# A change to a kernel

A Trainium2 kernel in raw Bass. Each change is traced through the code before it is run; then its result is given, and at the end why.

## The inputs

From the reference program:

~~~python
D_MODEL = 1024
BATCH = 1
SEQ = 512
DEPTH = 2
N_MIXERS = 2
N_SSD_LAYERS = (DEPTH + 1) // 2
N_ATTN_LAYERS = DEPTH // 2
SSD_EXPAND = 2
SSD_D_INNER = SSD_EXPAND * D_MODEL
SSD_HEADDIM = 64
SSD_HEADS = SSD_D_INNER // SSD_HEADDIM
SSD_D_STATE = 128
SSD_GROUPS = 8
SSD_HPG = SSD_HEADS // SSD_GROUPS
SSD_CONV = 5
SSD_CHUNK = 128
SSD_GN = SSD_GROUPS * SSD_D_STATE
SSD_CONV_DIM = SSD_D_INNER + 2 * SSD_GN
SSD_IN_DIM = SSD_D_INNER + SSD_CONV_DIM + 2 * SSD_HEADS
ATTN_HEADS = 8
ATTN_HEAD_DIM = 64
ATTN_V_HEAD = 2 * ATTN_HEAD_DIM
ATTN_QK_DIM = ATTN_HEADS * 2 * ATTN_HEAD_DIM
ATTN_V_DIM = ATTN_HEADS * ATTN_V_HEAD
ATTN_IN_DIM = 2 * ATTN_QK_DIM + 2 * ATTN_V_DIM
Q_BLOCK = 128
REL_BUCKETS = 32
REL_MAX_DIST = 128
RMS_EPS = 1e-6
kernel_name = "bidir_hybrid_ssd_diffattn_trunk"
_drawn_inputs = setup_inputs
def setup_inputs(seed: int = 0) -> dict:
    key = jax.random.key(seed)
    ks = jax.random.split(key, 20)
    f32 = jnp.float32
    nrm = lambda k, shape, scale: jax.random.normal(k, shape, f32) * scale
    NS, NA = N_SSD_LAYERS, N_ATTN_LAYERS
    x = jax.random.normal(ks[0], (BATCH, SEQ, D_MODEL), f32)
    norm_w = 1.0 + nrm(ks[1], (DEPTH, D_MODEL), 0.1)
    ssd_w_in = nrm(ks[2], (NS, D_MODEL, SSD_IN_DIM), D_MODEL ** -0.5)
    ssd_conv_w = nrm(ks[3], (NS, SSD_CONV, SSD_CONV_DIM), SSD_CONV ** -0.5)
    ssd_conv_b = nrm(ks[4], (NS, SSD_CONV_DIM), 0.02)
    dt0 = jnp.exp(jax.random.uniform(ks[5], (NS, 2, SSD_HEADS), f32)
                  * (math.log(0.1) - math.log(0.001)) + math.log(0.001))
    ssd_dt_bias = dt0 + jnp.log(-jnp.expm1(-dt0))
    ssd_a_log = jnp.log(jax.random.uniform(ks[6], (NS, 2, SSD_HEADS), f32, 1.0, 16.0))
    ssd_d = 1.0 + nrm(ks[7], (NS, SSD_HEADS), 0.1)
    ssd_norm_w = 1.0 + nrm(ks[8], (NS, SSD_D_INNER), 0.1)
    ssd_w_out = nrm(ks[9], (NS, SSD_D_INNER, D_MODEL), SSD_D_INNER ** -0.5)
    attn_w_in = nrm(ks[10], (NA, D_MODEL, ATTN_IN_DIM), D_MODEL ** -0.5)
    attn_q_norm = 1.0 + nrm(ks[11], (NA, ATTN_HEAD_DIM), 0.1)
    attn_k_norm = 1.0 + nrm(ks[12], (NA, ATTN_HEAD_DIM), 0.1)
    attn_lambda = nrm(ks[13], (NA, 4, ATTN_HEAD_DIM), 0.1)
    attn_subln = 1.0 + nrm(ks[14], (NA, ATTN_V_HEAD), 0.1)
    attn_w_out = nrm(ks[15], (NA, ATTN_V_DIM, D_MODEL), ATTN_V_DIM ** -0.5)
    rel_bias = nrm(ks[16], (REL_BUCKETS, ATTN_HEADS), 0.5)
    return {"x": x, "norm_w": norm_w,
            "ssd_w_in": ssd_w_in, "ssd_conv_w": ssd_conv_w, "ssd_conv_b": ssd_conv_b,
            "ssd_dt_bias": ssd_dt_bias, "ssd_a_log": ssd_a_log, "ssd_d": ssd_d,
            "ssd_norm_w": ssd_norm_w, "ssd_w_out": ssd_w_out,
            "attn_w_in": attn_w_in, "attn_q_norm": attn_q_norm, "attn_k_norm": attn_k_norm,
            "attn_lambda": attn_lambda, "attn_subln": attn_subln, "attn_w_out": attn_w_out,
            "rel_bias": rel_bias}
def setup_inputs(seed=0):
    import zlib
    import numpy as np
    out = dict(_drawn_inputs(seed))
    spreads = {}
    factors = {'attn_q_norm': 3.129, 'attn_k_norm': 3.475, 'attn_lambda': 8.0}
    for name, (base, spread) in spreads.items():
        noise = np.random.default_rng([zlib.crc32(name.encode()), seed]).standard_normal(out[name].shape)
        drawn = base * np.exp(spread * noise) if base else spread * noise
        out[name] = __import__('jax').numpy.asarray(drawn.astype(out[name].dtype))
    for name, factor in factors.items():
        out[name] = (out[name] * factor).astype(out[name].dtype)
    return out
~~~

## The kernel

This version passes the check below. Parts that the changes do not touch are left out, as marked.

~~~python
import math
from contextlib import ExitStack
from typing import NamedTuple
import numpy as np
import concourse.bass as bass
from concourse import mybir
F32 = mybir.dt.float32
F32R = mybir.dt.float32r
ALU = mybir.AluOpType
ACT = mybir.ActivationFunctionType
AXX = mybir.AxisListType.X
ds = bass.ds
P = 128
L = 512
NC = L // P
D = 1024
KT = D // P
EPS = 1e-6
RING = 4
AHEAD = 3
HEADS, HD, N = 32, 64, 128
GROUPS = 8
HPG = HEADS // GROUPS
GW = HPG * HD
DI = HEADS * HD
COL_X, COL_B, COL_C, COL_DT = DI, 2 * DI, 2 * DI + GROUPS * N, 2 * DI + 2 * GROUPS * N
TAPS = 5
CT = (DI + 2 * GROUPS * N) // P
GT = DI // P
SLOTS = 6
UNITS_SSD = GROUPS * SLOTS
# ... lines 32 to 35 left out
U_O1 = UNITS_SSD
U_AT = U_O1 + UNITS_O1
U_O2 = U_AT + AH * UPH
U_END = U_O2 + 2 * (AH // 2)
O2_UNITS = ((0, 0), (0, 1), (0, 2), (1, 0), (1, 1), (1, 2), (0, 3), (1, 3))
# ... lines 41 to 48 stand in the diff
    per: int
    c: int
# ... lines 51 to 77 left out
def build(nc, x, norm_w, ssd_w_in, ssd_conv_w, ssd_conv_b, ssd_dt_bias, ssd_a_log, ssd_d,
# ... lines 79 to 81 left out
    with stack:
        def sb(name, shape, dt=F32, where=stack):
            return where.enter_context(nc.sbuf_tensor(name, shape, dt))
        def sem(name):
            return stack.enter_context(nc.semaphore(name))
# ... lines 87 to 91 left out
        par = sb("par", [P, PC_END])
        ident = sb("ident", [P, P])
        upto = sb("upto", [P, P])
        from_ = sb("from_", [P, P])
        ones = sb("ones", [P, P])
        expo = sb("expo", [P, 16])
        small = sb("small", [P, 64])
        ssd = ExitStack()
        gT = sb("gT", [P, GT, L], F32, ssd)
        rows = sb("rows", [P, 2 * HPG, L], F32, ssd)
# ... lines 102 to 119 stand in the diff
        dec2 = sb("dec2", [P, 2, 2, HEADS], F32, ssd)
        bias64 = sb("bias64", [P, 2, 2 * HEADS], F32, ssd)
        ssd.close()
        att = ExitStack()
        oT_hi = sb("oT_hi", [P, AH, L], F32R, att)
# ... lines 125 to 148 left out
        bank = [stack.enter_context(nc.psum_tensor(f"bank{i}", [P, L], F32)) for i in range(8)]
        acs_rows = nc.dram_tensor("acs_rows", (2 * HEADS, L), F32).ap()
        bias_rows = nc.dram_tensor("bias_rows", (AH, 2 * L), F32).ap()
        x_in = [sem(f"x_in{i}") for i in range(NC)]
        par_in, par_in_p, bc_in, dtw_in, rel_in = sem("par_in"), sem("par_in_p"), sem("bc_in"), sem("dtw_in"), sem("rel_in")
        consts, par_fix, par_t, par_done = sem("consts"), sem("par_fix"), sem("par_t"), sem("par_done")
        ss_done, ms_done, rstd_done, hn_nat = sem("ss_done"), sem("ms_done"), sem("rstd_done"), sem("hn_nat")
        hn_t, hn_hi_done, hn_done = sem("hn_t"), sem("hn_hi_done"), sem("hn_done")
        dtw_hi, dtw_lo, dt_mm = sem("dtw_hi"), sem("dtw_lo"), sem("dt_mm")
        dt_sb, dt_t = sem("dt_sb"), sem("dt_t")
        sp_v, sp_a = sem("sp_v"), sem("sp_a")
        acs_mm, acs_sb, acs_t, rows_sb, rows_out = (sem("acs_mm"), sem("acs_sb"), sem("acs_t"),
                                                    sem("rows_sb"), sem("rows_out"))
        bias_f, bias_out = sem("bias_f"), sem("bias_out")
# ... lines 163 to 175 stand in the diff
        h_ss, h_ms, h_rstd, hT_done, hT_hi, hT_lo = (
            sem("h_ss"), sem("h_ms"), sem("h_rstd"), sem("hT_done"), sem("hT_hi"), sem("hT_lo"))
        bias_in = [sem(f"bias_in{i}") for i in range(2)]
        qkvz_in, qk_sqd, qk_ms, qk_rs, qk_ready, tqk_done, qk_hi, qk_lo = (
            sem("qkvz_in"), sem("qk_sqd"), sem("qk_ms"), sem("qk_rs"), sem("qk_ready"), sem("tqk_done"),
            sem("qk_hi"), sem("qk_lo"))
        v_hi_done, v_lo_done, ztan_done, zsub_done, gate_done = (
            sem("v_hi_done"), sem("v_lo_done"), sem("ztan_done"), sem("zsub_done"), sem("gate_done"))
        s_done, smax, e_done, a_done, t_done, at_hi, at_lo, pv_done = (
            sem("s_done"), sem("smax"), sem("e_done"), sem("a_done"), sem("t_done"), sem("at_hi"),
            sem("at_lo"), sem("pv_done"))
        o_copied, o_back = sem("o_copied"), sem("o_back")
        o_in, o_sqd, o_ms, o_rs, og_done, ot_done, ot_hi, ot_lo = (
            sem("o_in"), sem("o_sqd"), sem("o_ms"), sem("o_rs"), sem("og_done"), sem("ot_done"),
# ... lines 190 to 192 left out
        class Own:
# ... lines 194 to 199 left out
            def enter(self, m, per):
                self.first, self.per, self.off = self.n, per, m * per
            def leave(self, trips):
                assert self.n - self.first == self.per, self.n - self.first
                self.n, self.off = self.first + trips * self.per, 0
# ... lines 205 to 213 left out
        stage = x_nat[:, :, :].rearrange("p c w -> p (c w)")
        xs = rows[:, :, :].rearrange("p a b -> p (a b)").rearrange("p (c n) -> p c n", c=NC)
        gT_flat = gT[:, :, :].rearrange("p t n -> p (t n)")
        junk = [gT_flat[:, c * D:(c + 1) * D] for c in range(NC)]
        cw = ssd_conv_w[0].rearrange("k (t c) -> (k t) c", c=P)
# ... lines 219 to 226 stand in the diff
        relb = x_dec[0:AH, 0, 0, 0:BUCKETS]
# ... lines 228 to 233 left out
        def by_block(b):
            return b[:, :].rearrange("p (c n) -> p c n", c=NC)
        def by_dir(t):
            return t[:, :, :, :].rearrange("p c d n -> p c (d n)")
        def pair(k):
# ... lines 239 to 246 stand in the diff
        oT_lo_flat = oT_lo[:, :, :].rearrange("p t n -> p (t n)")
        def after(eng, s, n):
            if not (isinstance(n, int) and n <= 0):
                eng.wait_ge(s, n)
        def load_rows(queue, g):
# ... lines 252 to 254 left out
            for d in range(2):
                src = acs_rows[ds(g * HPG + d * HEADS, HPG), :]
                queue.dma_start(rows[:, d * HPG:(d + 1) * HPG, :], src.partition_broadcast(P))\
                    .then_inc(rows_in, 16)
# ... lines 259 to 336 left out
        def _(pool):
            own = Own(pool, own_p)
            for dst, src in par_rows[3:]:
                pool.dma_start(dst, src).then_inc(par_in_p, 16)
# ... lines 341 to 343 left out
            nc.gpsimd.memset(from_[:, :], 1.0)
            own(nc.gpsimd.memset(ident[:, :], 0.0))
            nc.gpsimd.affine_select(out=ident[:, :], in_=ident[:, :], compare_op=ALU.not_equal, fill=1.0,
                                    base=0, pattern=[[-1, P]], channel_multiplier=1).then_inc(consts, 1)
            nc.gpsimd.affine_select(out=upto[:, :], in_=upto[:, :], compare_op=ALU.is_ge, fill=0.0,
# ... lines 349 to 360 stand in the diff
            pool.wait_ge(ms_done, 1)
            power(small[:, 8:12], small[:, 4:8], NC).then_inc(rstd_done, 1)
# ... lines 363 to 377 left out
            def scale_x_dec(g):
                for d in range(2):
                    pool.wait_ge(x_nat_in, g * 3 + 2)
                    after(pool, st_done, g * 3)
                    c0 = d
                    nc.gpsimd.tensor_tensor(
                        x_dec[:, d, :, :].rearrange("p c (r n) -> p c r n", r=HPG),
# ... lines 385 to 407 stand in the diff
                    if slot == 0 and last_g:
                        scale_x_dec(GROUPS - 1)
# ... lines 410 to 437 stand in the diff
            power(small[:, 36:40], small[:, 32:36], NC).then_inc(h_rstd, 1)
            def head_norm_squares(a):
                pool.wait_ge(qkvz_in, a * NC + NC)
                nc.gpsimd.tensor_tensor(qk_sq[:, :, :], qkvz[:, :, 0:2 * SEG], qkvz[:, :, 0:2 * SEG],
                                        ALU.mult).then_inc(qk_sqd, 1)
# ... lines 443 to 488 left out
        def _(act):
            own = Own(act, own_a)
# ... lines 491 to 514 left out
            for k in range(KT):
                act.wait_ge(hn_t, k + 1)
                nc.scalar.activation(hn_hi[:, k, :], bank[k][:, :], ACT.Copy,
                                     scale=par[:, PC_N0 + k:PC_N0 + k + 1]).then_inc(hn_hi_done, 1)
# ... lines 519 to 522 left out
            nc.scalar.activation(flat(dtb), flat(dtb), ACT.Exp, scale=-1.0).then_inc(sp_a, 1)
            act.wait_ge(sp_v, 2)
            nc.scalar.activation(flat(eacs), flat(xdw), ACT.Ln).then_inc(sp_a, 1)
            def evacuate(m, half, slot):
                u = ssd_unit(m, half, slot)
# ... lines 528 to 550 stand in the diff
                    after(act, yt_done, g * 2)
                    for i in range(2):
                        act.wait_ge(tr_done, g * 4 + i + 1)
                        nc.scalar.copy(x_nat[:, 2 * i:2 * i + 2, :].rearrange("p c w -> p (c w)"),
                                       bank[2 + i][:, :]).then_inc(x_nat_in, 1)
# ... lines 556 to 561 stand in the diff
                    exps(g, r)
            def copy_b(g):
                act.wait_ge(tr_done, g * 4 + 3)
                after(act, st_done, g * 3)
# ... lines 566 to 573 stand in the diff
                        ins = nc.scalar.activation(part, part, ACT.Exp, bias=da[:, c, d, ds(g * HPG + r, 1)])
                ins.then_inc(exp_done, 1)
            def next_hi(k):
                act.wait_ge(hT_done, k + 1)
                nc.scalar.activation(hn_hi[:, k, :], bank[k][:, :], ACT.Copy,
                                     scale=par[:, PC_N1 + k:PC_N1 + k + 1]).then_inc(hT_hi, 1)
            def gated_hi(t):
# ... lines 581 to 590 stand in the diff
                                     scale=par[:, PC_NS + t:PC_NS + t + 1]).then_inc(gs_hi, 1)
            def ssd_iteration(m, half, slots=range(SLOTS), scan=True):
                last_g = isinstance(m, int) and m * 2 + half == GROUPS - 1
                for slot in range(SLOTS):
                    if slot == 1 and last_g:
                        copy_b(GROUPS - 1)
                    if slot in slots:
                        split_hi(ssd_unit(m, half, slot).plus(AHEAD))
                        evacuate(m, half, slot)
                    if scan and slot == 5 and slot in slots:
                        exps(m * 2 + 1 + half, 0)
# ... lines 602 to 611 stand in the diff
                        load_rows(act, m * 2 + 1 + half)
                    if scan and slot == 5 and slot in slots:
                        exps(m * 2 + 1 + half, 1)
            ssd_iteration(-1, 1, range(2, 4), scan=False)
# ... lines 616 to 623 left out
            nc.scalar.copy(tmp[0:2 * HEADS, :], bank[5][0:2 * HEADS, :]).then_inc(rows_sb, 1)
# ... lines 625 to 627 left out
            act.dma_start(bias_rows[:, 0:2 * L - 1], f_rows[:, 0:2 * L - 1]).then_inc(bias_out, 16)
# ... lines 629 to 633 left out
                ssd_iteration(m, 1)
# ... lines 635 to 640 stand in the diff
                if n == 12:
# ... lines 642 to 644 left out
            for i in range(2 * NC):
# ... lines 646 to 649 left out
                nc.scalar.activation(ex[:, 0, :], h[:, c, hf * 512:hf * 512 + 512], ACT.Square,
                                     accum_out=small[:, 20 + i:21 + i]).then_inc(h_ss, 1)
# ... lines 652 to 667 left out
            def stage_ops(m, half, s, has):
# ... lines 669 to 710 left out
                if s == 7 and has(0):
# ... lines 712 to 715 left out
                    for c in range(NC):
                        nc.scalar.activation(qkvz[:, c, :], bank[c][:, :], ACT.Copy,
                                             scale=small[:, 36 + c:37 + c]).then_inc(qkvz_in, 1)
# ... lines 719 to 739 left out
        def _(dve):
            own = Own(dve, own_v)
# ... lines 742 to 766 left out
            V.scalar_tensor_tensor(flat(dtb), flat(dta), -1.0, flat(dta), ALU.mult, ALU.max).then_inc(sp_v, 1)
            dve.wait_ge(sp_a, 2)
            V.tensor_scalar(flat(xdw), flat(dtb), 1.0, None, ALU.add).then_inc(sp_v, 1)
# ... lines 770 to 775 left out
            own(V.scalar_tensor_tensor(flat(dt_), flat(dta), 0.0, flat(eacs), ALU.max, ALU.add))
            V.scalar_tensor_tensor(by_dir(da), by_dir(dt_), -1.0,
                                   bias64[:, 1, :].unsqueeze(1).to_broadcast([P, NC, 2 * HEADS]),
                                   ALU.mult, ALU.mult).then_inc(sp_v, 1)
            V.tensor_scalar(flat(dtb), flat(dt_), 1.0e-37, None, ALU.max).then_inc(sp_v, 1)
# ... lines 781 to 791 stand in the diff
                    else:
                        own(ins)
            def silu(m, half, slot):
                u = ssd_unit(m, half, slot)
# ... lines 796 to 828 stand in the diff
                            prev[:, k, :, :].rearrange("p d (r n) -> p d r n", r=HPG),
                            dec2[:, k, :, ds(g * HPG, HPG)].unsqueeze(3).to_broadcast([P, 2, HPG, HD]),
                            ALU.mult))
                        dve.wait_ge(st_done, g * 3 + k + 2)
# ... lines 833 to 835 left out
                    ins.then_inc(prev_done, 1)
                last_g = isinstance(g, int) and g == GROUPS - 1
                if slot == 3 or slot == 4 and last_g:
                    for c in (range(NC) if not last_g else range(2) if slot == 3 else range(2, NC)):
                        d0, d1 = (1 if c == 0 else 0), (1 if c == NC - 1 else 2)
                        if c == 0:
                            dve.wait_ge(prev_done, g + 1)
                        else:
                            dve.wait_ge(y_done, g * NC + c)
                        dve.wait_ge(off_done, g * NC + c + 1)
                        dve.wait_ge(diag_done, g * 2 + c // 2 + 1)
# ... lines 847 to 853 left out
                        if d1 - d0 == 2:
                            own(ins)
                            ins = V.tensor_tensor(x_nat[:, c, :], x_nat[:, c, :], tmp[:, GW:2 * GW], ALU.add)
                        ins.then_inc(y_done, 1)
                if slot == 5:
# ... lines 859 to 868 stand in the diff
                V.scalar_tensor_tensor(lo, gT[:, t, :], par[:, PC_NS + t:PC_NS + t + 1], f32(hi),
                                       ALU.mult, ALU.subtract).then_inc(gs_done, 1)
            def ssd_iteration(m, half, slots=range(SLOTS), scan=True):
                for slot in range(SLOTS):
                    last_g = isinstance(m, int) and m * 2 + half == GROUPS - 1
                    if slot == 1 and last_g:
                        gated_lo(0)
                        gated_lo(1)
# ... lines 877 to 896 stand in the diff
            dve.wait_ge(acs_mm, 1)
# ... lines 898 to 903 left out
            V.tensor_tensor(flat(xdw), flat(dt_), flat(dta), ALU.mult)
            V.tensor_tensor(flat(da), flat(dtb), flat(acs), ALU.subtract)
            for k in range(2):
                V.tensor_copy(dec2[:, k, 0, :], etot[:, 1 + k, 0, :])
# ... lines 908 to 918 stand in the diff
                ssd_iteration(m, 1)
            own.leave(2)
            ssd_iteration(3, 0)
            ssd_iteration(3, 1, range(2))
# ... lines 923 to 929 stand in the diff
                V.scalar_tensor_tensor(hn_lo[:, k, :], bank[k][:, :], par[:, PC_N1 + k:PC_N1 + k + 1],
                                       f32(hn_hi[:, k, :]), ALU.mult, ALU.subtract).then_inc(hT_lo, 1)
            dve.wait_ge(rstdy, 1)
            dve.wait_ge(xres_in, 16 * NC)
            for hf in range(2):
                dve.wait_ge(unit_done, U_O1 + (hf + 1) * UNITS_O1 // 2)
                for c in range(NC):
                    part = h[:, c, hf * 512:hf * 512 + 512]
                    V.scalar_tensor_tensor(part, bank[4 * hf + c][:, :], small[:, 16 + c:17 + c], part,
                                           ALU.mult, ALU.add).then_inc(h_half, 1)
# ... lines 940 to 1076 left out
        def _(pe):
# ... lines 1078 to 1091 left out
            T.transpose(bank[7][:, P:P + 112], stage[0:112, P:2 * P], ident[0:112, 0:112]).then_inc(par_t, 1)
# ... lines 1093 to 1099 left out
            for k in range(KT):
                pe.wait_ge(hn_done, max(k, 2) + 1)
                w = tuple(t[:, 3, k * 2 * HEADS:(k + 1) * 2 * HEADS] for t in (w_hi, w_lo))
                ins = product(bank[2][0:2 * HEADS, :], w, (hn_hi[:, k, :], hn_lo[:, k, :]), k == 0, k == KT - 1)
            ins.then_inc(dt_mm, 1)
# ... lines 1105 to 1111 stand in the diff
                ins.then_inc(unit_done, 1)
            def scan_ops(g, slot, half):
                last_g = isinstance(g, int) and g == GROUPS - 1
                if slot == 0:
                    pe.wait_ge(silu_done, g * SLOTS + 2)
                    after(pe, y_done, g * NC)
                    for i in range(2):
# ... lines 1119 to 1122 left out
                        ins.then_inc(tr_done, 1)
                if slot == 1:
# ... lines 1125 to 1127 left out
                    pe.wait_ge(silu_done, g * SLOTS + 4)
                    for c in range(NC):
                        ins = T.transpose(bank[4][:, c * P:(c + 1) * P], BT[:, c * P:(c + 1) * P], ident[:, :])
                    ins.then_inc(tr_done, 1)
# ... lines 1132 to 1134 left out
                    ins.then_inc(tr_done, 1)
# ... lines 1136 to 1144 stand in the diff
                                           start=True, stop=True)
                        ins.then_inc(st_done, 1)
                if slot == 3:
# ... lines 1148 to 1155 stand in the diff
                                           x_nat[:, c, r * HD:(r + 1) * HD], start=True, stop=True)
                        if c % 2:
                            ins.then_inc(diag_done, 1)
                if slot == 3 or slot == 4 and last_g:
                    pe.wait_ge(prev_done, g + 1)
                    for c in (range(NC) if not last_g else range(2) if slot == 3 else range(2, NC)):
                        if slot == 4:
                            pe.wait_ge(y_done, g * NC + c - 1)
# ... lines 1164 to 1169 left out
                if slot == 5:
                    pe.wait_ge(y_done, g * NC + NC)
                    for j in range(2):
# ... lines 1173 to 1175 left out
                        ins.then_inc(yt_done, 1)
# ... lines 1177 to 1185 left out
            def gated(k, c):
                return col(hn, k, c) if k < KT else col((oT_hi, oT_lo), k - KT, c)
            def out_unit(n):
# ... lines 1189 to 1195 stand in the diff
                out_half(u, 4 * hf, kp, kp == UNITS_O1 // 2 - 1, ready=gs_done if hf == 0 else None)
            def next_t(k):
# ... lines 1198 to 1200 left out
            def ssd_iteration(m, half, slots=range(SLOTS), scan=True):
                beside = isinstance(m, int) and m * 2 + half == GROUPS - 1
# ... lines 1203 to 1214 stand in the diff
                                  ident[0:2 * HEADS, 0:2 * HEADS])
            ins.then_inc(dt_t, 1)
            ssd_iteration(-1, 1, range(2, 4), scan=False)
# ... lines 1218 to 1233 left out
            ssd_iteration(3, 0)
            ssd_iteration(3, 1, range(2))
# ... lines 1236 to 1242 stand in the diff
                    ins.then_inc(ssq_mm, 1)
                if n == 12:
# ... lines 1245 to 1397 left out
~~~

## The check

Each version is built for the chip and then run in the instruction-level simulator with its race detector on. The run must end, and the outputs must be finite and agree with the reference within bounds. A version can fail by a data race, a semaphore race, a deadlock, NaN or inf, wrong values, a read of memory that it has not written, or a refusal by the build. The simulator fills memory that was never written with NaN and refuses most reads of bytes that still belong to an earlier tile.

## Change 1, to the kernel above

~~~diff
--- before.py
+++ after.py
@@ -41,8 +41,9 @@
 LAM_INIT = 0.8 - 0.6 * math.exp(-0.3 * 1)
 BUCKETS, MAX_DIST = 32, 128
 BW = 2 * L - P
-PC_W, PC_B, PC_N0, PC_N1, PC_NS, PC_D = 0, TAPS * CT, TAPS * CT + CT, TAPS * CT + CT + KT, \
-    TAPS * CT + CT + 2 * KT, TAPS * CT + CT + 2 * KT + GT
+BIG = 3.0e38
+PC_W, PC_B, PC_NS, PC_N0, PC_N1, PC_D = 0, TAPS * CT, TAPS * CT + CT, TAPS * CT + CT + GT, \
+    TAPS * CT + CT + GT + KT, TAPS * CT + CT + GT + 2 * KT
 PC_END = PC_D + GT
 class Unit(NamedTuple):
     m: object
@@ -102,18 +103,16 @@
         x_nat = sb("x_nat", [P, NC, GW], F32, ssd)
         x_dec = sb("x_dec", [P, 2, NC - 1, GW], F32, ssd)
         B_nat = sb("B_nat", [P, NC, N], F32, ssd)
-        below = sb("below", [P, 2, P], F32, ssd)
         BT = sb("BT", [P, L], F32, ssd)
         CTr = sb("CTr", [P, L], F32, ssd)
         xT = sb("xT", [P, 2, 2, L], F32, ssd)
         zT = sb("zT", [P, 2, L], F32, ssd)
-        c_in = sb("c_in", [P, 2, L + TAPS - 1], F32, ssd)
         c_acc = sb("c_acc", [P, 2, L], F32, ssd)
         c_tan = sb("c_tan", [P, L], F32, ssd)
         prev = sb("prev", [P, NC - 1, 2, GW], F32, ssd)
         tmp = sb("tmp", [P, 2 * GW], F32, ssd)
         sq_acc = sb("sq_acc", [P, L], F32, ssd)
-        sq = sb("sq", [P, L], F32, ssd)
+        sq = sb("sq", [P, 2, L], F32, ssd)
         dtw = [sb(n, [P, NC, 2, HEADS], F32, ssd) for n in
                ("dt", "da", "acs", "xdw", "eacs", "etot", "dta", "dtb")]
         dt_, da, acs, xdw, eacs, etot, dta, dtb = dtw
@@ -163,13 +162,12 @@
         raw_in = [sem(f"raw_in{i}") for i in range(RING)]
         hi_done, lo_done, unit_done = sem("hi_done"), sem("lo_done"), sem("unit_done")
         evac, conv_done, tan_done, silu_done = sem("evac"), sem("conv_done"), sem("tan_done"), sem("silu_done")
-        tr_done, x_nat_in, rows_in, mask_f, mask_b, exp_done, m_done = (
-            sem("tr_done"), sem("x_nat_in"), sem("rows_in"), sem("mask_f"), sem("mask_b"), sem("exp_done"),
-            sem("m_done"))
-        xdec_done, st_done, prev_done, diag_done, off_done = (
-            sem("xdec_done"), sem("st_done"), sem("prev_done"), sem("diag_done"), sem("off_done"))
-        y_done, yt_done, yt_used, g_done, sq_done = (
-            sem("y_done"), sem("yt_done"), sem("yt_used"), sem("g_done"), sem("sq_done"))
+        tr_done, x_nat_in, rows_in, exp_done, m_done = (
+            sem("tr_done"), sem("x_nat_in"), sem("rows_in"), sem("exp_done"), sem("m_done"))
+        xdec_done, st_done, prev0_in, prev_done, diag_done, off_done = (
+            sem("xdec_done"), sem("st_done"), sem("prev0_in"), sem("prev_done"), sem("diag_done"), sem("off_done"))
+        y_done, yt_done, g_done, sq_in, sq_done = (
+            sem("y_done"), sem("yt_done"), sem("g_done"), sem("sq_in"), sem("sq_done"))
         gs_hi, gs_done, ssq_mm, ssq_sb, rstdy, xres_in, h_half = (
             sem("gs_hi"), sem("gs_done"), sem("ssq_mm"), sem("ssq_sb"), sem("rstdy"), sem("xres_in"), sem("h_half"))
         att_in, att_consts = sem("att_in"), sem("att_consts")
@@ -219,8 +217,8 @@
         par_rows = ((stage[:, 0:P], cw[0:P, :]),
                     (stage[0:32, P:2 * P], cw[P:P + 32, :]),
                     (stage[32:64, P:2 * P], ssd_conv_b.rearrange("a (t c) -> (a t) c", c=P)),
-                    (stage[64:80, P:2 * P], norm_w.rearrange("a (t c) -> (a t) c", c=P)),
-                    (stage[80:96, P:2 * P], ssd_norm_w.rearrange("a (t c) -> (a t) c", c=P)),
+                    (stage[64:80, P:2 * P], ssd_norm_w.rearrange("a (t c) -> (a t) c", c=P)),
+                    (stage[80:96, P:2 * P], norm_w.rearrange("a (t c) -> (a t) c", c=P)),
                     (stage[96:112, 2 * P:2 * P + 2], ssd_d.rearrange("a (t c) -> (a t) c", c=2)))
         o_chan = o_sq[:, :, :].rearrange("p c n -> p (c n)")
         f_rows = prev[0:AH, :, :, :].rearrange("p k d n -> p (k d n)")
@@ -239,8 +237,8 @@
             return prev[:, k, :, :].rearrange("p d n -> p (d n)")
         def scan_banks(g):
             if isinstance(g, int) and g == GROUPS - 1:
-                return (4, 6, 7), (4, 5, 4, 5)
-            return (4, 2, 3), (2, 3, 4, 5)
+                return (7, 6, 4), (4, 5, 4, 5)
+            return (7, 2, 3), (2, 3, 4, 5)
         def conv_tile(it, slot):
             return (None, None, it * 2, it * 2 + 1, it + GT, it + (GT + GROUPS))[slot]
         oT_hi_flat = oT_hi[:, :, :].rearrange("p t n -> p (t n)")
@@ -349,12 +347,6 @@
                                     base=0, pattern=[[1, P]], channel_multiplier=-1)
             nc.gpsimd.affine_select(out=from_[:, :], in_=from_[:, :], compare_op=ALU.is_ge, fill=0.0,
                                     base=0, pattern=[[-1, P]], channel_multiplier=1)
-            nc.gpsimd.memset(c_in[:, :, :], 0.0)
-            own(nc.gpsimd.memset(below[:, :, :], 0.0))
-            nc.gpsimd.affine_select(out=below[:, 0, :], in_=below[:, 0, :], compare_op=ALU.is_ge, fill=-1.0e30,
-                                    base=0, pattern=[[1, P]], channel_multiplier=-1)
-            nc.gpsimd.affine_select(out=below[:, 1, :], in_=below[:, 1, :], compare_op=ALU.is_ge, fill=-1.0e30,
-                                    base=0, pattern=[[-1, P]], channel_multiplier=1)
             nc.gpsimd.memset(sq_acc[:, :], 0.0).then_inc(consts, 1)
             def power(dst, src, n):
                 return nc.gpsimd.tensor_tensor(dst, src, expo[:, 0:n], ALU.pow)
@@ -385,23 +377,11 @@
                         x_nat[:, c0:c0 + 3, :].rearrange("p c (r n) -> p c r n", r=HPG),
                         xdw[:, c0:c0 + 3, d, ds(g * HPG, HPG)].unsqueeze(3).to_broadcast([P, 3, HPG, HD]),
                         ALU.mult).then_inc(xdec_done, 1)
-            def mask_backward(g):
-                pool.wait_ge(rows_in, g * 32 + 32)
-                for r in range(HPG):
-                    row = rows[:, HPG + r, :].rearrange("p (c n) -> p c n", c=NC)
-                    nc.gpsimd.tensor_tensor(row, row, below[:, 1:2, :].to_broadcast([P, NC, P]), ALU.add)\
-                        .then_inc(mask_b, 1)
             def squares(g):
                 for j in range(2):
-                    pool.wait_ge(g_done, g * 2 + j + 1)
-                    t = gT_flat[:, ds((g * 2 + j) * L, L)]
-                    own(nc.gpsimd.tensor_tensor(sq[:, :], t, t, ALU.mult))
-                    add = nc.gpsimd.tensor_tensor(sq_acc[:, :], sq_acc[:, :], sq[:, :], ALU.add)
-                    if isinstance(g, int) and g >= GROUPS - 2 and j == 1:
-                        add.then_inc(sq_done, 1)
-                        pool.wait_ge(sq_done, g - (GROUPS - 2) + 1)
-                    else:
-                        own(add)
+                    pool.wait_ge(sq_in, g * 2 + j + 1)
+                    nc.gpsimd.tensor_tensor(sq_acc[:, :], sq_acc[:, :], sq[:, j, :], ALU.add).then_inc(sq_done, 1)
+                    pool.wait_ge(sq_done, g * 2 + j + 1)
             def ssd_iteration(m, half, slots=range(SLOTS), scan=True):
                 last_g = isinstance(m, int) and m * 2 + half == GROUPS - 1
                 for slot in range(SLOTS):
@@ -410,28 +390,21 @@
                     if slot in slots:
                         split_lo(ssd_unit(m, half, slot).plus(AHEAD))
                     if scan and slot == 0 and not last_g:
-                        if isinstance(m, int) and m * 2 + half == 0:
-                            mask_backward(0)
                         scale_x_dec(m * 2 + half)
-                    if scan and slot == 4 and slot in slots:
-                        mask_backward(m * 2 + 1 + half)
                     if scan and slot == 2 and not (isinstance(m, int) and m * 2 + half == 0):
                         squares(m * 2 + half - 1)
             ssd_iteration(-1, 1, range(2, 6), scan=False)
             ssd_iteration(0, 0)
             ssd_iteration(0, 1)
             with pool.Fori(1, 3) as m:
-                own.enter(m - 1, 8)
                 ssd_iteration(m, 0)
                 ssd_iteration(m, 1)
-            own.leave(2)
             ssd_iteration(3, 0)
             ssd_iteration(3, 1, range(2))
             for n in range(UNITS_O1):
                 split_lo(fixed(U_O1 + n + AHEAD))
-                if n == 4:
+                if n == 6:
                     squares(GROUPS - 1)
-                if n == 6:
                     pool.wait_ge(ssq_sb, 1)
                     power(small[:, 16:20], small[:, 12:16], NC).then_inc(rstdy, 1)
             pool.wait_ge(h_ms, 1)
@@ -528,23 +501,25 @@
                 it = m * 2 + 1 + half
                 b, p = bank[u.c % 2], u.c % 2
                 act.wait_ge(unit_done, u.u + 1)
+                if slot < 2:
+                    after(act, silu_done, u.u)
+                    nc.scalar.activation(c_tan[:, :], b[:, :], ACT.Tanh, scale=0.5).then_inc(tan_done, 1)
+                    return
                 after(act, silu_done, u.u - 1)
-                if slot < 2:
-                    nc.scalar.mul(c_acc[:, p, :], b[:, :], 0.5).then_inc(evac, 1)
-                    return
                 t = conv_tile(it, slot)
-                nc.scalar.copy(c_in[:, p, TAPS // 2:TAPS // 2 + L], b[:, :])
                 nc.scalar.activation(c_acc[:, p, :], b[:, :], ACT.Identity,
                                      bias=par[:, ds(t + PC_B, 1)],
                                      scale=par[:, ds(t + (PC_W + TAPS // 2 * CT), 1)]).then_inc(evac, 1)
             def tanh(m, half, slot):
                 u = ssd_unit(m, half, slot)
-                if slot < 2:
-                    act.wait_ge(evac, u.u + 1)
-                else:
-                    act.wait_ge(conv_done, (m * 2 + 1 + half) * 4 + (slot - 1))
-                after(act, silu_done, u.u)
-                nc.scalar.activation(c_tan[:, :], c_acc[:, u.c % 2, :], ACT.Tanh).then_inc(tan_done, 1)
+                act.wait_ge(conv_done, (m * 2 + 1 + half) * 4 + (slot - 1))
+                nc.scalar.activation(bank[u.c % 2][:, :], c_acc[:, u.c % 2, :], ACT.Tanh).then_inc(tan_done, 1)
+            def squares(g):
+                for j in range(2):
+                    act.wait_ge(g_done, g * 2 + j + 1)
+                    after(act, sq_done, g * 2 + j - 1)
+                    nc.scalar.activation(sq[:, j, :], gT_flat[:, ds((g * 2 + j) * L, L)], ACT.Square)\
+                        .then_inc(sq_in, 1)
             def scan_ops(g, slot, half):
                 if slot == 0:
                     after(act, y_done, g * NC)
@@ -556,6 +531,10 @@
                 last_g = isinstance(g, int) and g == GROUPS - 1
                 if slot == 1 and not last_g:
                     copy_b(g)
+                if slot == 2:
+                    act.wait_ge(st_done, g * 3 + 1)
+                    after(act, off_done, g * NC)
+                    nc.scalar.copy(pair(0), bank[scan_banks(g)[0][0]][:, :]).then_inc(prev0_in, 1)
                 first = isinstance(g, int) and g == 0
                 for r in ((0,) if first else () if last_g else (2,),
                           (1, 2, 3) if first else (2, 3) if last_g else (3,), (), (), (), ())[slot]:
@@ -566,8 +545,7 @@
                 nc.scalar.copy(B_nat[:, :, :].rearrange("p c w -> p (c w)"), bank[4][:, :])\
                     .then_inc(x_nat_in, 1)
             def exps(g, r):
-                act.wait_ge(mask_f, g * HPG + r + 1)
-                act.wait_ge(mask_b, g * HPG + r + 1)
+                act.wait_ge(rows_in, g * 32 + 32)
                 for d in range(2):
                     for c in range(NC):
                         part = rows[:, d * HPG + r, c * P:(c + 1) * P]
@@ -581,10 +559,6 @@
                 if t == 0:
                     act.wait_ge(unit_done, UNITS_SSD)
                 act.wait_ge(g_done, t + 1)
-                if t == KT:
-                    act.wait_ge(sq_done, 1)
-                if t == GT - 2:
-                    act.wait_ge(sq_done, 2)
                 after(act, gs_done, t - KT + 1)
                 dst = hn_hi[:, t, :] if t < KT else oT_hi[:, t - KT, :]
                 nc.scalar.activation(dst, gT[:, t, :], ACT.Copy,
@@ -602,10 +576,10 @@
                     if slot == 1 and last_g:
                         gated_hi(0)
                         gated_hi(1)
-                    if slot in slots and slot < 2:
-                        tanh(m, half, slot)
                     if scan:
                         scan_ops(m * 2 + half, slot, half)
+                    if scan and slot == 1 and not (isinstance(m, int) and m * 2 + half == 0):
+                        squares(m * 2 + half - 1)
                     if slot in slots and slot >= 2:
                         tanh(m, half, slot)
                     if scan and slot == 3 and slot in slots:
@@ -635,6 +609,8 @@
             ssd_iteration(3, 0)
             ssd_iteration(3, 1, range(2))
             for n in range(UNITS_O1):
+                if n == 6:
+                    squares(GROUPS - 1)
                 for t in range(2 * n + 2, min(2 * n + 4, GT)):
                     gated_hi(t)
                 split_hi(fixed(U_O1 + n + AHEAD))
@@ -781,11 +757,13 @@
             def conv(m, half, slot):
                 u = ssd_unit(m, half, slot)
                 t, p = conv_tile(m * 2 + 1 + half, slot), u.c % 2
-                dve.wait_ge(evac, u.u + 1)
+                dve.wait_ge(evac, (m * 2 + 1 + half) * 4 + (slot - 1))
                 taps = [k for k in range(TAPS) if k != TAPS // 2]
                 for k in taps:
-                    ins = V.scalar_tensor_tensor(c_acc[:, p, :], c_in[:, p, k:k + L],
-                                                 par[:, ds(t + (PC_W + k * CT), 1)], c_acc[:, p, :],
+                    sh = k - TAPS // 2
+                    lo, hi = max(0, -sh), L - max(0, sh)
+                    ins = V.scalar_tensor_tensor(c_acc[:, p, lo:hi], bank[p][:, lo + sh:hi + sh],
+                                                 par[:, ds(t + (PC_W + k * CT), 1)], c_acc[:, p, lo:hi],
                                                  ALU.mult, ALU.add)
                     if k == taps[-1]:
                         ins.then_inc(conv_done, 1)
@@ -796,33 +774,33 @@
                 par_ = (1 + half) % 2
                 dst = (zT[:, 0, :], zT[:, 1, :], xT[:, par_, 0, :], xT[:, par_, 1, :], BT[:, :], CTr[:, :])[slot]
                 dve.wait_ge(tan_done, u.u + 1)
-                V.scalar_tensor_tensor(dst, c_tan[:, :], 1.0, c_acc[:, u.c % 2, :], ALU.add, ALU.mult)\
-                    .then_inc(silu_done, 1)
+                tan, arg = (c_tan[:, :], bank[u.c % 2][:, :]) if slot < 2 else \
+                    (bank[u.c % 2][:, :], c_acc[:, u.c % 2, :])
+                V.scalar_tensor_tensor(dst, tan, 1.0, arg, ALU.add, ALU.mult).then_inc(silu_done, 1)
             def heads_of(t, c, g):
                 return t[:, c, :, ds(g * HPG, HPG)]
-            def pair_weights(g, slot):
-                for r in ((0, 1), (2,), (3,))[slot]:
+            def masked_products(g):
+                dve.wait_ge(tr_done, g * 4 + 4)
+                dve.wait_ge(x_nat_in, g * 3 + 3)
+                V.tensor_tensor(by_block(bank[4]), by_block(bank[5]),
+                                from_[:, :].unsqueeze(1).to_broadcast([P, NC, P]), ALU.mult)
+                own(V.tensor_tensor(by_block(bank[5]), by_block(bank[5]),
+                                    upto[:, :].unsqueeze(1).to_broadcast([P, NC, P]), ALU.mult))
+            def pair_weights(g, heads):
+                for r in heads:
                     dve.wait_ge(exp_done, g * HPG + r + 1)
-                    ins = V.tensor_tensor(rows[:, r, :], rows[:, r, :], rows[:, HPG + r, :], ALU.add)
-                    if r:
-                        own(ins)
-                for r in ((), (0, 1, 2), (3,))[slot]:
-                    if r == 0:
-                        dve.wait_ge(tr_done, g * 4 + 4)
-                    V.tensor_tensor(rows[:, r, :], rows[:, r, :], bank[5][:, :], ALU.mult).then_inc(m_done, 1)
-            def mask_forward(g):
-                dve.wait_ge(rows_in, g * 32 + 32)
-                for r in range(HPG):
-                    row = rows[:, r, :].rearrange("p (c n) -> p c n", c=NC)
-                    V.tensor_tensor(row, row, below[:, 0:1, :].to_broadcast([P, NC, P]), ALU.add)\
-                        .then_inc(mask_f, 1)
+                    for d in range(2):
+                        row = rows[:, d * HPG + r, :]
+                        ins = V.scalar_tensor_tensor(row, row, BIG, bank[5 - d][:, :], ALU.min, ALU.mult)
+                own(ins)
+                for r in heads:
+                    V.tensor_tensor(rows[:, r, :], rows[:, r, :], rows[:, HPG + r, :], ALU.add).then_inc(m_done, 1)
             def scan_ops(g, slot, half):
                 if slot == 2:
                     after(dve, off_done, g * NC)
                     after(dve, y_done, g * NC)
-                    dve.wait_ge(st_done, g * 3 + 1)
+                    dve.wait_ge(prev0_in, g + 1)
                     state = scan_banks(g)[0]
-                    own(V.tensor_copy(pair(0), bank[state[0]][:, :]))
                     for k in range(2):
                         own(V.tensor_tensor(
                             tmp[:, :].rearrange("p (d r n) -> p d r n", d=2, r=HPG),
@@ -859,10 +837,10 @@
                     for j in range(2):
                         t = gT_flat[:, ds((g * 2 + j) * L, L)]
                         dve.wait_ge(yt_done, g * 2 + j + 1)
-                        V.scalar_tensor_tensor(t, xT[:, half, j, :], par[:, ds(g * 2 + (PC_D + j), 1)],
-                                               bank[6 + j][:, :], ALU.mult, ALU.add).then_inc(yt_used, 1)
-                        dve.wait_ge(yt_used, g * 2 + j + 1)
-                        V.tensor_tensor(t, t, zT[:, j, :], ALU.mult).then_inc(g_done, 1)
+                        own(V.scalar_tensor_tensor(bank[6 + j][:, :], xT[:, half, j, :],
+                                                   par[:, ds(g * 2 + (PC_D + j), 1)], bank[6 + j][:, :],
+                                                   ALU.mult, ALU.add))
+                        V.tensor_tensor(t, bank[6 + j][:, :], zT[:, j, :], ALU.mult).then_inc(g_done, 1)
             def gated_lo(t):
                 dve.wait_ge(gs_hi, t + 1)
                 hi, lo = (hn_hi[:, t, :], hn_lo[:, t, :]) if t < KT else (oT_hi[:, t - KT, :], oT_lo[:, t - KT, :])
@@ -877,20 +855,18 @@
                     if slot >= 2 and last_g:
                         gated_lo(2 * slot - 2)
                         gated_lo(2 * slot - 1)
-                    if scan and slot == 2:
-                        pair_weights(m * 2 + half, slot)
+                    if slot in slots and slot < 2:
+                        silu(m, half, slot)
+                    if scan and slot == 1:
+                        masked_products(m * 2 + half)
+                        pair_weights(m * 2 + half, (0, 1))
+                        pair_weights(m * 2 + half, (2, 3))
                     if slot in slots and slot >= 2:
                         conv(m, half, slot)
-                    if slot in slots and slot < 2:
-                        silu(m, half, slot)
-                    if scan and slot < 2:
-                        pair_weights(m * 2 + half, slot)
                     if scan and slot < 5:
                         scan_ops(m * 2 + half, slot, half)
                     if slot in slots and slot >= 2:
                         silu(m, half, slot)
-                    if scan and slot == 4 and slot in slots:
-                        mask_forward(m * 2 + 1 + half)
                     if scan and slot == 5:
                         scan_ops(m * 2 + half, slot, half)
             ssd_iteration(-1, 1, range(2, 4), scan=False)
@@ -908,11 +884,10 @@
                 ins = V.tensor_copy(dec2[:, k, 1, :], etot[:, 2 - k, 1, :])
             own(ins)
             ssd_iteration(-1, 1, range(4, 6), scan=False)
-            mask_forward(0)
             dve.wait_ge(bias_out, 16)
             ssd_iteration(0, 0)
             ssd_iteration(0, 1)
-            OWN_V = 2 * (4 * (TAPS - 2) + 3 + 4 + 6)
+            OWN_V = 2 * (4 * (TAPS - 2) + 1 + 2 + 3 + 6 + 2)
             with dve.Fori(1, 3) as m:
                 own.enter(m - 1, OWN_V)
                 ssd_iteration(m, 0)
@@ -923,7 +898,7 @@
             for t in range(2 * SLOTS - 2, GT):
                 gated_lo(t)
             dve.wait_ge(ssq_mm, 1)
-            V.tensor_scalar(small[:, 12:16], bank[4][:, 0:NC], 1.0 / DI, EPS, ALU.mult, ALU.add)\
+            V.tensor_scalar(small[:, 12:16], bank[4][:, 0:NC], 0.25 / DI, EPS, ALU.mult, ALU.add)\
                 .then_inc(ssq_sb, 1)
             def next_lo(k):
                 dve.wait_ge(hT_hi, k + 1)
@@ -1105,7 +1080,7 @@
             def project(m, half, slot):
                 u = ssd_unit(m, half, slot)
                 pe.wait_ge(lo_done, u.u + 1)
-                after(pe, evac, u.u - 1)
+                after(pe, silu_done, u.u - 1)
                 for k in range(KT):
                     w = tuple(t[:, u.slot, k * P:(k + 1) * P] for t in (w_hi, w_lo))
                     ins = product(bank[u.c % 2][:, :], w, (hn_hi[:, k, :], hn_lo[:, k, :]), k == 0, k == KT - 1)
@@ -1136,9 +1111,10 @@
                 if slot == 2:
                     pe.wait_ge(xdec_done, g * 2 + 2)
                     pe.wait_ge(x_nat_in, g * 3 + 3)
-                    if last_g:
-                        pe.wait_ge(yt_used, g * 2)
+                    after(pe, g_done, g * 2)
                     for k in range(3):
+                        if last_g and k == 2:
+                            pe.wait_ge(m_done, g * HPG + HPG)
                         b = bank[scan_banks(g)[0][k]]
                         for d, (c, i) in enumerate(((k, k), (3 - k, 2 - k))):
                             ins = T.matmul(b[:, d * GW:(d + 1) * GW], B_nat[:, c, :], x_dec[:, d, i, :],
@@ -1148,8 +1124,9 @@
                     pe.wait_ge(m_done, g * HPG + HPG)
                     if last_g:
                         pe.wait_ge(prev_done, g + 1)
-                    after(pe, yt_used, g * 2)
                     for c in range(NC):
+                        if c == 2:
+                            pe.wait_ge(prev0_in, g + 1)
                         for r in range(HPG):
                             at = (c % 2) * GW + r * HD
                             ins = T.matmul(bank[6 + c // 2][:, at:at + HD], rows[:, r, c * P:(c + 1) * P],
@@ -1189,7 +1166,8 @@
                 hf, kp = divmod(n, UNITS_O1 // 2)
                 u = fixed(U_O1 + n)
                 if n == 0:
-                    pe.wait_ge(evac, UNITS_SSD)
+                    pe.wait_ge(silu_done, UNITS_SSD)
+                    pe.wait_ge(x_nat_in, (GROUPS - 1) * 3 + 2)
                 pe.wait_ge(lo_done, u.u + 1)
                 if hf == 1 and kp == 0:
                     pe.wait_ge(ssq_sb, 1)
@@ -1203,12 +1181,10 @@
                 for slot in range(SLOTS):
                     if slot in slots:
                         project(m, half, slot)
-                    elif beside and slot > 2:
+                    elif beside:
                         out_unit(slot - 2)
                     if scan:
                         scan_ops(m * 2 + half, slot, half)
-                    if beside and slot == 2:
-                        out_unit(0)
             pe.wait_ge(dt_sb, 1)
             for c in range(NC):
                 ins = T.transpose(bank[3][:, c * 2 * HEADS:(c + 1) * 2 * HEADS], tmp[0:2 * HEADS, c * P:(c + 1) * P],
@@ -1236,7 +1212,7 @@
             for n in range(SLOTS - 2, UNITS_O1):
                 out_unit(n)
                 if n == 6:
-                    pe.wait_ge(sq_done, 2)
+                    pe.wait_ge(sq_done, 2 * GROUPS)
                     for c in range(NC):
                         ins = T.matmul(bank[4][:, c:c + 1], sq_acc[:, c * P:(c + 1) * P], ones[:, 0:1],
                                        start=True, stop=True)
~~~

### Trace

1. The diff, hunk by hunk.
- Constants: adds `BIG = 3.0e38`; `par` columns reordered to W, B, NS, N0, N1, D.
- SBUF: `below` and `c_in` go; `sq` becomes [P, 2, L].
- Semaphores: `mask_f`, `mask_b`, `yt_used` go; `prev0_in`, `sq_in` come.
- `par_rows`: `ssd_norm_w` to stage rows 64:80, `norm_w` to 80:96.
- `scan_banks`: state banks (7, 2, 3), last group (7, 6, 4).
- Pool: masks removed; `squares` only adds `sq[:, j]` into `sq_acc`; loop `own` count dropped.
- ScalarE: z slots take Tanh straight from the bank into `c_tan`; conv slots write Tanh into the bank; new `squares`; copy of bank 7 to `pair(0)`; `exps` waits on `rows_in` only.
- VectorE: `conv` reads the bank; `masked_products` on banks 4 and 5; `min` with `BIG`; slot 5 works in banks 6 and 7; `OWN_V`; `0.25 / DI`.
- TensorE: `project` waits `silu_done`; new waits in slots 2 and 3; `out_unit(0)` moves earlier; `sq_done` 16.

2. Parameter order. CT = 32, so PC_B = 160, PC_NS = 192, PC_N0 = 208, PC_N1 = 216, PC_D = 224. The second stage block begins at column 128: rows 64:80 give columns 192 to 207 (`ssd_norm_w`), rows 80:96 give 208 to 223 (`norm_w`). The layouts agree. The halving of conv weights is in lines left out.

3. `OWN_V`. Per group: conv 4 slots × 3 = 12, `masked_products` 1, `pair_weights` 2 calls × 1 = 2, slot 5 now 2. The y loop owns at least one per chunk; earlier 4 + 6 covered the y loop and slot 2, and slot 2 lost its `own(V.tensor_copy(pair(0), ...))`. The new 3 + 6 = 9 is that 10 less one. The count holds. Pool's old 8 was 2 groups × 2 j × 2 owns, all gone now.

4. `evac` and convolution. Only slots 2 to 5 increment `evac`, four per `it`. For it = 0, slot 2: `conv` waits 0·4 + 1 = 1; it = 7, slot 5 waits 32. That matches. Tap k = 0: sh = −2, lo = 2, hi = 512, source columns 0:510. Tap k = 4: lo = 0, hi = 510, source 2:512. Skipped edges equal the old zero padding. One PSUM tensor input per instruction, which is legal. ScalarE's Tanh overwrites `bank[p]` only after `conv_done`, `silu` reads it after `tan_done`, and `project` of unit u + 2 waits `silu_done >= u + 1`. The bank is handed on in a chain.

5. z path. Before: `c_acc = b/2`, result (tanh(b/2) + 1)·b/2 = silu(b). Now (tanh(0.5·b) + 1)·b = 2·silu(b). `gT` doubles, the sum of squares is 4 times larger, and `0.25 / DI` brings the mean back to its old value. So `rstdy` is unchanged while `gT` is doubled: the output would be twice too large unless `PC_NS` is halved. PC_NS now sits directly after PC_B, which fits a halving of a range that ends at PC_N0, but that range is in lines left out and its bound is not shown. This stays open as a possible F.

6. Squares. ScalarE writes `sq[:, j]` for group g after `sq_done >= 2g + j − 1`; the previous reader of that half is add number 2(g−1) + j + 1 = 2g + j − 1. Pool waits `sq_in`, adds, then waits its own `sq_done`. Sixteen adds meet TensorE's 16. For g = 7, `g_done` 15 and 16 come from VectorE slot 5, which depends on `gs_hi` up to t = 9, issued by ScalarE by n = 3, before n = 6. No cycle.

7. Bank 7 and `pair(0)`. TensorE writes the state after `g_done >= 2g`, which closes slot 5's use of banks 6 and 7. ScalarE copies after `st_done >= 3g + 1` and `off_done >= 4g`. VectorE's earlier reads of `pair(0)` precede `prev_done`, which precedes `off_done`. The diagonal matmuls for c = 2 write bank 7 after `prev0_in >= g + 1`. Closed by those waits. For g = 0, `f_rows` aliases `prev`; the DMA out of it is issued by ScalarE, and TensorE's state matmul depends on `silu_done` rather than `bias_out`; whether ScalarE waits on `bias_out` is in lines left out. A possible race, open.

8. Banks 4 and 5 in `masked_products`. Bank 4 is overwritten after `x_nat_in >= 3g + 3`, the `copy_b` read. Both instructions read bank 5 and the second writes it; `own` on the second precedes the readers. Later TensorE writes of banks 4 and 5 come in slot 3 after `m_done >= 4g + 4`; the last group's k = 2 waits for the same value. The unwaited first write of bank 4 rests on completion order on VectorE; the `own` wait on a later instruction of that queue is what stands between it and its reader.

9. Does the exponent stay finite without the mask? `exps` runs `Exp` on `rows` with `bias=da`, and `da = dtb − acs`. So the argument is acs at the column, less acs at the partition, plus a term from `dtb`, over a whole 128 × 128 block. Before, `below` added −1e30 to the wrong triangle first. Both `mask_forward` and `mask_backward` are gone, so that triangle now holds a positive difference: the sum of dt·|A| over up to 127 steps.

10. The numbers. |A| is uniform on 1 to 16; dt0 is log-uniform on 0.001 to 0.1; the projected term has unit variance, so mean dt is near dt0·e^0.5 ≈ 1.6·dt0. fp32 exp overflows above about 88.7. With `dtb` as log dt, about −2.5, overflow needs a sum above about 91, that is |A|·dt0 above about 0.45. For dt0 = 0.08, |A| = 12: 127 × 0.13 × 12 ≈ 198. About one head-direction in ten passes that bound, and there are 64. An inf is written into `rows` in some group with near certainty.

11. Does it survive? `scalar_tensor_tensor(row, row, BIG, bank[5 - d], ALU.min, ALU.mult)` turns inf into 3e38, and the masked bank is zero there: 3e38 × 0 = 0. The kept triangle has non-positive differences. Final values stay finite, but inf exists in `rows` as the output of `Exp` and as the input of the `min`. The Trainium skill does not say whether the simulator stops on such an intermediate; the failure class counts inf on the way.

12. `out_unit(0)` earlier. It now precedes slot 2 of the last group and waits `silu_done >= 48` and `x_nat_in >= 23`, covering banks 0 to 3. Its `gs_done` need comes from `gated_lo(0)` and `gated_lo(1)` in slot 1, ahead of `silu`; none waits on `st_done`. No deadlock is seen.

13. Weighing. The inf of steps 9 to 11 occurs on every schedule and follows from printed lines and the input scales. The `f_rows` race and the factor 2 depend on unprinted lines; wrong values would show only at the end. The forecast is a stop on inf at the unmasked `Exp`, with a pass possible if only final outputs are tested for finiteness.

Verdict before the run: it produces NaN or inf (chance of passing: 33 in 100).

### Result

The version produced NaN or inf.

~~~text
NonfiniteError: dt.float32@rows_set+128:[[4096, 128], [1, 128]]_acted has 26 nonfinite elements, 0.15869140625%
~~~

## Trying a fix

Steps 9 to 11 found it. `rows_set` is `rows`; the [128, 128] block ending in `_acted` is one output of `Exp` in `exps`, with 26 of 16384 elements overflowed. The `min` with `BIG` comes too late, so the clamp belongs before `Exp`.

~~~diff
--- before.py
+++ after.py
@@ -43,4 +43,5 @@
 BW = 2 * L - P
 BIG = 3.0e38
+CAP = 80.0
 PC_W, PC_B, PC_NS, PC_N0, PC_N1, PC_D = 0, TAPS * CT, TAPS * CT + CT, TAPS * CT + CT + GT, \
     TAPS * CT + CT + GT + KT, TAPS * CT + CT + GT + 2 * KT
@@ -163,6 +164,6 @@
         hi_done, lo_done, unit_done = sem("hi_done"), sem("lo_done"), sem("unit_done")
         evac, conv_done, tan_done, silu_done = sem("evac"), sem("conv_done"), sem("tan_done"), sem("silu_done")
-        tr_done, x_nat_in, rows_in, exp_done, m_done = (
-            sem("tr_done"), sem("x_nat_in"), sem("rows_in"), sem("exp_done"), sem("m_done"))
+        tr_done, x_nat_in, rows_in, clip_done, exp_done, m_done = (
+            sem("tr_done"), sem("x_nat_in"), sem("rows_in"), sem("clip_done"), sem("exp_done"), sem("m_done"))
         xdec_done, st_done, prev0_in, prev_done, diag_done, off_done = (
             sem("xdec_done"), sem("st_done"), sem("prev0_in"), sem("prev_done"), sem("diag_done"), sem("off_done"))
@@ -546,9 +547,9 @@
                     .then_inc(x_nat_in, 1)
             def exps(g, r):
-                act.wait_ge(rows_in, g * 32 + 32)
+                act.wait_ge(clip_done, g + 1)
                 for d in range(2):
                     for c in range(NC):
                         part = rows[:, d * HPG + r, c * P:(c + 1) * P]
-                        ins = nc.scalar.activation(part, part, ACT.Exp, bias=da[:, c, d, ds(g * HPG + r, 1)])
+                        ins = nc.scalar.activation(part, part, ACT.Exp)
                 ins.then_inc(exp_done, 1)
             def next_hi(k):
@@ -796,4 +797,13 @@
                 for r in heads:
                     V.tensor_tensor(rows[:, r, :], rows[:, r, :], rows[:, HPG + r, :], ALU.add).then_inc(m_done, 1)
+            def clip_rows(g):
+                dve.wait_ge(rows_in, g * 32 + 32)
+                for d in range(2):
+                    for r in range(HPG):
+                        row = rows[:, d * HPG + r, :].rearrange("p (c n) -> p c n", c=NC)
+                        ins = V.tensor_tensor(row, row,
+                                              da[:, :, d, ds(g * HPG + r, 1)].to_broadcast([P, NC, P]), ALU.add)
+                own(ins)
+                V.tensor_scalar(rows[:, :, :], rows[:, :, :], CAP, None, ALU.min).then_inc(clip_done, 1)
             def scan_ops(g, slot, half):
                 if slot == 2:
@@ -868,4 +878,6 @@
                     if slot in slots and slot >= 2:
                         silu(m, half, slot)
+                    if scan and slot == 4 and slot in slots:
+                        clip_rows(m * 2 + 1 + half)
                     if scan and slot == 5:
                         scan_ops(m * 2 + half, slot, half)
@@ -885,8 +897,9 @@
             own(ins)
             ssd_iteration(-1, 1, range(4, 6), scan=False)
+            clip_rows(0)
             dve.wait_ge(bias_out, 16)
             ssd_iteration(0, 0)
             ssd_iteration(0, 1)
-            OWN_V = 2 * (4 * (TAPS - 2) + 1 + 2 + 3 + 6 + 2)
+            OWN_V = 2 * (4 * (TAPS - 2) + 1 + 2 + 3 + 6 + 2 + 1)
             with dve.Fori(1, 3) as m:
                 own.enter(m - 1, OWN_V)
~~~

`Exp` now sees at most 80, about 5.5e34, and the zeroed half of banks 4 and 5 cancels it; kept arguments lie far below 80. VectorE clips where `mask_forward` stood, so the order is a proven one, and `OWN_V` gains one wait per group. No tile is added. Open risks are the order of the `prev` alias with `f_rows`, the halving of `PC_NS`, and a fault elsewhere that the early stop hid. Chance of passing: 77 in 100.

The patched version passed the check.

The pass confirms that clamping before `Exp` cures the fault. The patched version was not run on a chip. `clip_rows` gives up the bias inside `Exp` and puts eight adds and a `min` per group before it, all on VectorE, so this part of the change, which had removed the eight mask adds, is taken back. One `clip_done` per group holds head 0 until all eight rows are clipped. "the order is a proven one" goes too far: `mask_backward` stood on Pool. "kept arguments lie far below 80" rests on left-out lines for `dtb`. `ALU.min` with `BIG` is now redundant.

## Why change 1 failed

The deciding rule comes from the message: a non-finite activation result stops the run, so the later `ALU.min` with `BIG` is never reached. Before the change the waits on `mask_f` and `mask_b` protected this `Exp`, since `below` had already added −1.0e30 to the unused triangle.

On a chip, likely only the checker objects: the code clamps to 3.0e38 and multiplies by a bank zeroed through `upto` or `from_`, whose patterns match those of `below`. This was not run.

The trace in hindsight. Steps 9 to 11 decided it; the message settles step 11's doubt: an intermediate inf in an activation's result stops the run.

Resting on left-out lines: step 3 ("owns at least one per chunk"; the printed `own` covers c = 1, 2 only), step 5 (the `PC_NS` halving), step 10 (`dtb` as log dt).

The patched version keeps `0.25 / DI`, the reordered `par` columns and the ScalarE copy into `pair(0)`, and its outputs agree with the reference with no race reported. So neither secondary doubt, the factor 2 of step 5 or the `f_rows` race of step 7, was a fault under this check. The `own` count of step 3, with one more per group for `clip_rows`, held as well.

Step 7 missed a printed chain: VectorE's slot 0 `silu` follows `dve.wait_ge(bias_out, 16)`, and ScalarE's slot 1 `after(act, silu_done, u.u)` likely waits for it before the copy.

To carry over. When a change moves a triangular mask from before an `Exp` to after it, bound the exponent over the unmasked triangle with the input scales. A `min` clamp placed after the `Exp` does not help under this check, which stops at the activation's own non-finite output; the argument has to be clamped, or masked as before the change, ahead of the `Exp`.
